# A change to a kernel

A Trainium2 kernel in Tile for eight cores. Each change is traced through the code before it is run; then its result is given, and at the end why.

## The inputs

From the reference program:

~~~python
D_MODEL = 1024
BATCH = 1
SEQ = 512
DEPTH = 2
SB_HEADS = 4
SB_HEAD_DIM = 128
SB_WIDTH = SB_HEADS * SB_HEAD_DIM
SB_BLOCK = 128
SSM_D_INNER = 3 * D_MODEL // 2
SSM_HEAD_DIM = 64
SSM_HEADS = SSM_D_INNER // SSM_HEAD_DIM
SSM_GROUPS = 8
SSM_STATE = 128
SSM_CONV = 4
SSM_CHUNK = 128
SSM_CONV_DIM = SSM_D_INNER + 2 * SSM_GROUPS * SSM_STATE
FFN_HIDDEN = 2816
NORM_EPS = 1e-6
DT_MIN = 1e-3
DT_MAX = 1e-1
IN_WIDTH = 3 * SB_WIDTH + SSM_D_INNER + SSM_CONV_DIM + SSM_HEADS + 2 * D_MODEL
IN_SPLITS = (
    SB_WIDTH,
    2 * SB_WIDTH,
    3 * SB_WIDTH,
    3 * SB_WIDTH + SSM_D_INNER,
    3 * SB_WIDTH + SSM_D_INNER + SSM_CONV_DIM,
    3 * SB_WIDTH + SSM_D_INNER + SSM_CONV_DIM + SSM_HEADS,
    3 * SB_WIDTH + SSM_D_INNER + SSM_CONV_DIM + SSM_HEADS + D_MODEL,
)
kernel_name = "hybrid_stickbreaking_mamba2_macaron"
_drawn_inputs = setup_float32
def setup_float32(seed: int = 0) -> dict:
    key = jax.random.key(0)
    ks = jax.random.split(key, 24)
    def dense(k, shape, fan_in):
        return jax.random.normal(k, shape, jnp.float32) * (fan_in ** -0.5)
    def gain(k, width):
        return 1.0 + 0.02 * jax.random.normal(k, (DEPTH, width), jnp.float32)
    dt = jnp.exp(jax.random.uniform(ks[8], (DEPTH, SSM_HEADS), jnp.float32,
                                    minval=math.log(DT_MIN), maxval=math.log(DT_MAX)))
    dt_bias = dt + jnp.log(-jnp.expm1(-dt))
    a_log = jnp.log(jax.random.uniform(ks[9], (DEPTH, SSM_HEADS), jnp.float32, minval=1.0, maxval=16.0))
    return {
        "x": jax.random.normal(ks[0], (BATCH, SEQ, D_MODEL), jnp.float32),
        "ffn1_norm": gain(ks[1], D_MODEL),
        "ffn1_w_up": dense(ks[2], (DEPTH, D_MODEL, 2 * FFN_HIDDEN), D_MODEL),
        "ffn1_w_down": dense(ks[3], (DEPTH, FFN_HIDDEN, D_MODEL), FFN_HIDDEN),
        "mix_norm": gain(ks[4], D_MODEL),
        "w_in": dense(ks[5], (DEPTH, D_MODEL, IN_WIDTH), D_MODEL),
        "conv_w": dense(ks[6], (DEPTH, SSM_CONV, SSM_CONV_DIM), SSM_CONV),
        "conv_b": 0.02 * jax.random.normal(ks[7], (DEPTH, SSM_CONV_DIM), jnp.float32),
        "dt_bias": dt_bias,
        "a_log": a_log,
        "d_skip": 1.0 + 0.02 * jax.random.normal(ks[10], (DEPTH, SSM_HEADS), jnp.float32),
        "ssm_norm": gain(ks[11], SSM_D_INNER),
        "w_branch_sb": dense(ks[12], (DEPTH, SB_WIDTH, D_MODEL), SB_WIDTH),
        "w_branch_ssm": dense(ks[13], (DEPTH, SSM_D_INNER, D_MODEL), SSM_D_INNER),
        "w_out": dense(ks[14], (DEPTH, D_MODEL, D_MODEL), D_MODEL),
        "ffn2_norm": gain(ks[15], D_MODEL),
        "ffn2_w_up": dense(ks[16], (DEPTH, D_MODEL, 2 * FFN_HIDDEN), D_MODEL),
        "ffn2_w_down": dense(ks[17], (DEPTH, FFN_HIDDEN, D_MODEL), FFN_HIDDEN),
        "final_norm": 1.0 + 0.02 * jax.random.normal(ks[18], (D_MODEL,), jnp.float32),
    }
def setup_float32(seed=0):
    import zlib
    import numpy as np
    out = dict(_drawn_inputs(seed))
    spreads = {}
    factors = {'ffn1_norm': 4.034,
     'conv_b': 2.958,
     'd_skip': 7.104,
     'ssm_norm': 4.299,
     'ffn2_norm': 5.583,
     'final_norm': 2.906}
    for name, (base, spread) in spreads.items():
        noise = np.random.default_rng([zlib.crc32(name.encode()), seed]).standard_normal(out[name].shape)
        drawn = base * np.exp(spread * noise) if base else spread * noise
        out[name] = __import__('jax').numpy.asarray(drawn.astype(out[name].dtype))
    for name, factor in factors.items():
        out[name] = (out[name] * factor).astype(out[name].dtype)
    return out
def setup_inputs():
    return {k: jnp.asarray(v).astype(jnp.bfloat16) for k, v in setup_float32(0).items()}
~~~

## The kernel

This version passes the check below.

~~~python
import ml_dtypes
import numpy as np
from concourse import mybir
import concourse.bass as bass
F32 = mybir.dt.float32
BF = mybir.dt.bfloat16
AF = mybir.ActivationFunctionType
OP = mybir.AluOpType
AX = mybir.AxisListType
ALL = ("core_a", "core_b", "hbm")
G = [list(range(8))]
HALF = 256
DH = 128 ** -0.5
TICK = 1 / 1950.0
HID = (118, 117, 117)
def input_shard_spec():
    return {
        "x": (None, None, ALL),
        "ffn1_norm": (None, ALL),
        "mix_norm": (None, ALL),
        "ffn2_norm": (None, ALL),
        "ffn1_w_down": (None, None, ALL),
        "ffn2_w_down": (None, None, ALL),
        "ssm_norm": (None, ALL),
        "dt_bias": (None, ALL),
        "a_log": (None, ALL),
        "d_skip": (None, ALL),
        "w_branch_sb": (None, None, ALL),
        "w_branch_ssm": (None, None, ALL),
        "final_norm": (ALL,),
        "w_out": (None, None, ALL),
    }
def constants():
    i = np.arange(128)
    ident = np.eye(128, dtype=np.float32)
    tri = (i[None, :] >= i[:, None]).astype(np.float32)
    after = (i[:, None] > i[None, :]).astype(np.float32)
    suf = -(i[:, None] >= i[None, :]).astype(np.float32)
    nt = (1.0 - tri) * -30000.0
    table = np.concatenate([ident, tri, suf, -np.ones((128, 128), np.float32), after, nt, nt, nt], axis=1)
    per_core = np.zeros((8, 128, 130), np.float32)
    for r in range(8):
        s = r % 2
        keep = (i[:, None] < 64 * s + np.arange(64)[None, :]).astype(np.float32)
        per_core[r, :, 0:64] = keep
        per_core[r, :, 64:128] = (1.0 - keep) * -30000.0
        per_core[r, :, 128] = DH * (1 - s)
        per_core[r, :, 129] = DH * s
    return table.astype(ml_dtypes.bfloat16), per_core
def kernel(tc, ins, outs):
    nc = tc.nc
    with (
        nc.allow_low_precision(reason="bf16 operands, float32 accumulation"),
        tc.sbuf_pool(name="cst", bufs=1) as cst,
        tc.sbuf_pool(name="wts", bufs=1) as wts,
        tc.sbuf_pool(name="wk", bufs=2) as wk,
        tc.psum_pool(name="ps", bufs=8) as psp,
    ):
        Kernel(tc, nc, ins, outs, cst, wts, wk, psp).run()
def flat(ap):
    return ap.rearrange("p a b -> p (a b)")
class Kernel:
    def __init__(self, tc, nc, ins, outs, cst, wts, wk, psp):
        self.tc, self.nc, self.ins, self.outs = tc, nc, ins, outs
        self.cst, self.wts, self.wk, self.psp = cst, wts, wk, psp
        self.sends = [0, 0]
        self.trigger = [None, None]
        self.before = [None, None]
        self.chores = []
        self.last_pool = None
        self.pe = 0.0
        self.loads = []
        self.early = 1000
    def psum(self):
        return self.psp.tile([128, 512], F32, name="ps", tag="ps", bufs=8)
    def t(self, shape, name, dtype=BF, bufs=None):
        if bufs is None:
            return self.wk.tile(shape, dtype, name=name, tag=name)
        return self.wk.tile(shape, dtype, name=name, tag=name, bufs=bufs)
    def mm(self, out, w, x, start, stop):
        n = 1
        for d in out.shape[1:]:
            n *= d
        self.pe += n * TICK
        self.nc.tensor.matmul(out, w, x, start=start, stop=stop)
    def act(self, out, in_, func, **kw):
        self.nc.scalar.activation(out, in_, func, **kw)
    def send(self, pieces, t, extra=False):
        stream = (t, 2 if extra else self.sends[t] % 2)
        if not extra:
            self.sends[t] += 1
            self.before[t] = self.trigger[t]
        with self.tc.collective(replica_groups=G, shared_outs=[d for d, _ in pieces], sems=len(pieces), stream=stream) as cc:
            prior = self.before[t]
            if prior is not None:
                dep = mybir.DependencyInfo(mybir.DependencyClass.NoSync, mybir.DependencyReason.DATA)
                self.tc.add_manual_dep(cc.barrier_signals[0], prior.ins.name, dep, reason="ready once the exchange before the last has landed")
            for sem, (dst, src) in zip(cc.sems, pieces):
                inc = cc.remote_dma_broadcast_einops(dst, src, remote_sem=sem, repeat="R p f -> S p R f")
                self.pool_next(cc.last_trigger)
                cc.wait_inc(sem, inc, acquire=[dst])
            self.trigger[t] = cc.last_trigger
    def pool_next(self, inst):
        if self.last_pool is not None:
            dep = mybir.DependencyInfo(mybir.DependencyClass.NoSync, mybir.DependencyReason.DATA)
            self.tc.add_manual_dep(inst.ins, self.last_pool.ins.name, dep, reason="GpSimd order")
        self.last_pool = inst
    def setup(self):
        nc, ins, cst = self.nc, self.ins, self.cst
        self.pid = nc.partition_id()
        table, per_core = constants()
        tab = nc.inline_tensor(table, name="ctab")
        pc = nc.inline_tensor(per_core, name="cpercore")
        self.xnat = cst.tile([128, 4, 128], BF, name="xnat")
        nc.sync.dma_start(out=self.xnat[:], in_=ins["x"][0].rearrange("(b p) d -> p b d", p=128))
        tb = cst.tile([128, 1024], BF, name="tb")
        nc.scalar.dma_start(out=tb[:, 0:128], in_=tab[:, 0:128])
        gc = cst.tile([128, 1], BF, name="gcol")
        nc.scalar.dma_start(out=gc[:], in_=ins["ffn1_norm"][0].unsqueeze(1))
        self.tab_rest = (tb[:, 128:1024], tab[:, 128:1024])
        self.pc = cst.tile([128, 130], F32, name="pc")
        self.pc_src = pc[bass.ds(self.pid, 1)].rearrange("o p f -> (o p) f")
        self.ones = cst.tile([128, HALF], BF, name="ones")
        nc.vector.memset(self.ones[:], 1.0)
        self.mhalf = cst.tile([128, 2], F32, name="mhalf")
        nc.vector.memset(self.mhalf[:], -0.5)
        self.ident, self.tri, self.suf, self.neg, self.after = (tb[:, 128 * i : 128 * i + 128] for i in range(5))
        self.negtri = tb[:, 640:1024]
        self.x = cst.tile([128, 512], F32, name="xres")
        self.g0 = cst.tile([128, 1], F32, name="g0")
        nc.vector.tensor_copy(self.g0[:], gc[:])
    def setup_late(self):
        nc = self.nc
        pcb = self.cst.tile([128, 128], BF, name="pcb")
        nc.vector.tensor_copy(pcb[:], self.pc[:, 0:128])
        self.keep, self.negmask = pcb[:, 0:64], pcb[:, 64:128]
    def load(self, out, in_):
        dma = self.nc.sync.dma_start(out=out, in_=in_)
        self.loads.append(dma)
        if len(self.loads) > 12:
            dep = mybir.DependencyInfo(mybir.DependencyClass.Sync, mybir.DependencyReason.DATA)
            self.tc.add_manual_dep(dma.ins, self.loads[-4 if len(self.loads) < self.early else -3].ins.name, dep, reason="few weight loads in flight")
    def load_ffn(self, pre, l):
        nc, ins, pid = self.nc, self.ins, self.pid
        wu = self.wts.tile([128, 8, 704], BF, name=f"wu_{pre}{l}", tag="wu", bufs=2)
        w = ins[pre + "_w_up"][l]
        for kk in range(4):
            for h in range(2):
                self.load(
                    out=wu[:, 2 * kk : 2 * kk + 2, 352 * h : 352 * h + 352],
                    in_=w[256 * kk : 256 * kk + 256, bass.ds(pid * 352 + 2816 * h, 352)].rearrange("(k p) c -> p k c", p=128),
                )
        wd = self.wts.tile([128, 8, 3, 128], BF, name=f"wd_{pre}{l}", tag="wd", bufs=2)
        d = ins[pre + "_w_down"][l].rearrange("(r q) c -> q r c", r=8)
        for kk in range(2):
            rr = slice(4 * kk, 4 * kk + 4)
            self.load(out=wd[0:117, rr], in_=d[0:351, rr].rearrange("(p i) r c -> p r i c", i=3))
        self.load(out=wd[117:118, :, 0, :], in_=d[351:352])
        return wu, wd
    def load_mix(self, l):
        nc, ins, pid = self.nc, self.ins, self.pid
        wi = self.wts.tile([128, 8, 1348], BF, name=f"wi{l}", tag="wi", bufs=1)
        w = ins["w_in"][l]
        hd = (pid // 2) * 128
        parts = [
            (256, pid * 192 + 3072, 256), (1088, pid * 3 + 6656, 3),
            (448, pid * 128 + 4608, 128), (576, pid * 128 + 5632, 128),
            (0, hd, 128), (128, hd + 512, 128), (960, hd + 1024, 128),
            (1091, pid * 192 + 1536, 256), (704, pid * 128 + 6680, 128), (832, pid * 128 + 7704, 128),
        ]
        for dst, src, n in parts:
            for kk in range(1 if n == 3 else 2):
                m = 8 if n == 3 else 4
                self.load(
                    out=wi[:, m * kk : m * kk + m, dst : dst + n],
                    in_=w[128 * m * kk : 128 * m * (kk + 1), bass.ds(src, n)].rearrange("(k p) c -> p k c", p=128),
                )
        wsb = self.wts.tile([128, 4, 128], BF, name=f"wsb{l}", tag="wsb")
        self.load(out=wsb[:], in_=ins["w_branch_sb"][l].rearrange("(h p) c -> p h c", p=128))
        wa = self.wts.tile([128, 8, 128], BF, name=f"wa{l}", tag="wa")
        if l == 0:
            self.wb = self.wts.tile([128, 2, 8, 128], BF, name="wb")
            nc.gpsimd.memset(self.wb[:], 0.0)
        wb = self.wb
        v = ins["w_branch_ssm"][l].rearrange("(r c) d -> c r d", c=192)
        for kk in range(2):
            self.load(out=wa[:, 4 * kk : 4 * kk + 4], in_=v[0:128, 4 * kk : 4 * kk + 4])
        self.load(out=wb[0:64, 0], in_=v[128:192])
        self.load(out=wb[64:128, 1], in_=v[128:192])
        wo = self.wts.tile([128, 8, 128], BF, name=f"wo{l}", tag="wo")
        for kk in range(2):
            self.load(out=wo[:, 4 * kk : 4 * kk + 4], in_=ins["w_out"][l, 512 * kk : 512 * kk + 512, :].rearrange("(k p) c -> p k c", p=128))
        return wi, wsb, wa, wb, wo
    def load_rows(self):
        nc, ins, pid = self.nc, self.ins, self.pid
        nc.sync.dma_start(out=self.tab_rest[0], in_=self.tab_rest[1])
        nc.sync.dma_start(out=self.pc[:], in_=self.pc_src)
        P = self.cst.tile([19, 512], BF, name="P")
        nc.vector.memset(P[:], 0.0)
        for i, n in enumerate(("ffn1_norm", "mix_norm", "ffn2_norm")):
            src = ins[n][:, :]
            nc.sync.dma_start(out=P[12 + 2 * i : 14 + 2 * i, 0:128], in_=src)
        nc.sync.dma_start(out=P[18:19, 0:128], in_=ins["final_norm"][:].unsqueeze(0))
        cw = ins["conv_w"][:, :, :].rearrange("l k c -> (l k) c")
        for lo, n, src in ((0, 8, cw), (8, 2, ins["conv_b"][:, :])):
            nc.gpsimd.dma_start(out=P[lo : lo + n, 0:192], in_=src[:, bass.ds(pid * 192, 192)])
            nc.gpsimd.dma_start(
                out=P[lo : lo + n, 256:512].rearrange("k (a c) -> k a c", a=2),
                in_=src[:, 1536:3584].rearrange("k (a c) -> k a c", a=2)[:, :, bass.ds(pid * 128, 128)],
            )
        nc.sync.dma_start(out=P[10:12, 0:192], in_=ins["ssm_norm"][:, :])
        row = self.cst.tile([128, 18], BF, name="row")
        for i, n in enumerate(("dt_bias", "a_log", "d_skip")):
            nc.sync.dma_start(out=row[:, 6 * i : 6 * i + 6], in_=ins[n][:, :].rearrange("l h -> (l h)").unsqueeze(0).to_broadcast([128, 6]))
        self.P, self.row = P, row
    def params(self):
        nc, P = self.nc, self.P
        ps = self.psum()
        for c in range(4):
            self.mm(ps[:, 19 * c : 19 * c + 19], P[:, 128 * c : 128 * c + 128], self.ident[0:19, 0:19], True, True)
        self.par = self.cst.tile([128, 4, 19], F32, name="par")
        nc.vector.tensor_copy(self.par[:], ps[:, 0:76].rearrange("p (a b) -> p a b", a=4))
        self.gain = [[self.par[:, 0, 12 + 2 * i + l : 13 + 2 * i + l] for i in range(3)] for l in range(2)]
        self.fn = self.par[:, 0, 18:19]
        self.parh = self.cst.tile([128, 4, 19], F32, name="parh")
        nc.vector.tensor_scalar(self.parh[:], self.par[:], 0.5, None, op0=OP.mult)
        n2 = self.cst.tile([128, 2], F32, name="norm2")
        for c in range(2):
            nc.vector.tensor_copy(n2[64 * c : 64 * c + 64, :], self.parh[0:64, 1, 10:12])
        self.norm2 = [n2[:, l : l + 1] for l in range(2)]
    def params_late(self):
        nc, row = self.nc, self.row
        self.setup_late()
        self.bc = self.cst.tile([128, 18], F32, name="bc")
        nc.vector.tensor_copy(self.bc[:], row[:])
        self.na = self.cst.tile([128, 6], F32, name="na")
        self.act(self.na[:], self.bc[:, 6:12], AF.Exp)
        nc.vector.tensor_scalar(self.na[:], self.na[:], -1.0, None, op0=OP.mult)
    def diag(self, out, cols, n):
        for k in range(n):
            self.chores.append(lambda k=k: self.act(out[:, k, :], self.ident, AF.Copy, scale=cols[:, k : k + 1]))
    def mix_taps(self, l):
        nc = self.nc
        dg = self.cst.tile([128, 4, 5, 128], BF, name=f"dg{l}")
        for c in range(4):
            self.diag(dg[:, c, 0:4, :], self.parh[:, c, 4 * l : 4 * l + 4], 4)
        self.diag(dg[:, :, 4, :], self.parh[:, :, 8 + l], 4)
        return dict(dg=dg, l=l, norm=self.parh[:, :, 10 + l : 11 + l])
    def mix_params(self, l, p):
        dI = self.cst.tile([128, 3, 128], BF, name=f"dI{l}")
        self.diag(dI[:], self.bc[:, 12 + 3 * l : 15 + 3 * l], 3)
        p.update(dtb=self.bc[:, 3 * l : 3 * l + 3], na=self.na[:, 3 * l : 3 * l + 3], dI=dI)
    def send_x(self, t, gain):
        nc = self.nc
        xs = self.x[:, HALF * t : HALF * t + HALF]
        m = self.t([128, 258], "xmsg")
        sq = self.t([128, HALF], "xsq")
        self.act(sq[:], xs, AF.Square)
        nc.vector.tensor_scalar(m[:, 0:HALF], xs, gain, None, op0=OP.mult)
        yield 0.9, 0
        ps = self.psum()
        for c in range(2):
            self.mm(ps[:, c : c + 1], sq[:, 128 * c : 128 * c + 128], self.ones[:, 0:1], True, True)
        self.act(m[:, 256:258], ps[:, 0:2], AF.Copy)
        g = self.t([128, 8, 258], "xg")
        self.send([(g[:], m[:])], t)
        return g
    def send_last(self, t, parts):
        nc = self.nc
        gs = []
        for c, (xb, sq) in enumerate(parts):
            m = self.t([128, 130], "lmsg")
            ps = self.psum()
            self.mm(ps[:, 0:128], xb[:], self.ident, True, True)
            self.mm(ps[:, 128:129], sq[:], self.ones[:, 0:1], True, True)
            nc.vector.tensor_copy(m[:, 0:129], ps[:, 0:129])
            g = self.t([128, 8, HALF], "hg", bufs=6)
            self.send([(g[:, :, 0:129], m[:, 0:129])], t, extra=c == 1)
            gs.append(g)
        yield 12.0 if t == 0 else 3.0
        for c, g in enumerate(gs):
            s = self.t([128, 2], "lsum", F32)
            nc.vector.tensor_reduce(s[:, 0:1], g[:, :, 128:129].rearrange("p r b -> p b r"), AX.X, OP.add)
            r = self.rsqrt(s[:, 0:1], 1.0 / 1024, "rs_l", 1)
            o = self.t([128, 8, 128], "oo")
            nc.vector.tensor_scalar(o[:, 0:6], g[:, 0:6, 0:128], r[:], None, op0=OP.mult)
            self.act(o[:, 6:8], g[:, 6:8, 0:128], AF.Copy, scale=r[:])
            lo = HALF * t + 128 * c
            (nc.sync, nc.scalar)[c].dma_start(out=self.outs[0][0, lo : lo + 128, :], in_=flat(o[:]))
    def norm_scale(self, g):
        nc = self.nc
        s = self.t([128, 2], "ssum", F32)
        nc.vector.tensor_reduce(s[:], g[:, :, 256:258].rearrange("p r b -> p b r"), AX.X, OP.add)
        return self.rsqrt(s[:], 1.0 / 1024, "rs_x")
    def rsqrt(self, s, scale, name, n=2):
        e = self.t([128, n], name + "e", F32)
        self.nc.vector.tensor_scalar(e[:], s, scale, 1e-6, op0=OP.mult, op1=OP.add)
        r = self.t([128, n], name, F32)
        self.pool_next(self.nc.gpsimd.tensor_tensor(r[:], e[:], self.mhalf[:, 0:n], op=OP.pow))
        return r
    def norm_diag(self, r):
        dgn = self.t([128, 2, 128], "dgn")
        for c in range(2):
            self.nc.vector.tensor_scalar(dgn[:, c, :], self.ident, r[:, c : c + 1], None, op0=OP.mult)
        return dgn
    def norm_row(self, dgn):
        ps = self.psum()
        for c in range(2):
            self.mm(ps[:, 128 * c : 128 * c + 128], self.ones[:, 0:128], dgn[:, c, :], True, True)
        rb = self.t([128, 1, HALF], "rb")
        self.act(rb[:, 0, :], ps[:, 0:HALF], AF.Copy)
        return rb
    def ffn(self, t, g, wu, wd, early=False, last=False):
        nc = self.nc
        r = self.norm_scale(g)
        dgn = self.norm_diag(r)
        h = self.t([128, 3, HALF], "hid")
        def gate(n, ps):
            gu = self.t([128, 2, HALF], "gu")
            nc.vector.tensor_tensor(gu[:n], ps[:n].rearrange("p (a b) -> p a b", a=2), rb[:n].to_broadcast([n, 2, HALF]), op=OP.mult)
            th = self.t([128, HALF], "silu")
            self.act(th[:n], gu[:n, 0, :], AF.Tanh, scale=0.5)
            return gu, th
        def product(i, n, gu, th):
            nc.vector.scalar_tensor_tensor(th[:n], th[:n], 1.0, gu[:n, 0, :], op0=OP.add, op1=OP.mult)
            nc.vector.tensor_tensor(h[:n, i, :], gu[:n, 1, :], th[:n], op=OP.mult)
        hg = [self.t([128, 8, HALF], "hg", bufs=6) for _ in range(3)]
        pss = []
        for i, n in enumerate(HID):
            ps = self.psum()
            pss.append(ps)
            for j in range(2):
                for k in range(8):
                    self.mm(ps[:n, HALF * j : HALF * j + HALF], wu[:, k, 352 * j + i : 352 * j + 352 : 3], g[:, k, 0:HALF], k == 0, k == 7)
                if (i, j) == ((0, 1) if early else (1, 0)):
                    rb = self.norm_row(dgn)
                    e0 = gate(HID[0], pss[0])
                if i == 2 and j == 0:
                    self.send([(hg[k][: HID[k]], h[: HID[k], k, :]) for k in range(2)], t)
                if j == 0:
                    yield 0.0
            if i == 1:
                e1 = gate(n, pss[1])
                product(0, HID[0], *e0)
                product(1, n, *e1)
            elif i == 2:
                product(2, n, *gate(n, pss[2]))
                yield 1.8, 0
                self.send([(hg[2][:n], h[:n, 2, :])], t, extra=True)
            if i < 2:
                yield 0.0
        if last:
            pq = [self.psum() for _ in range(2)]
        else:
            ps = self.psum()
        for i, n in enumerate(HID):
            yield (0.6, 0.0, 1.6)[i], 0
            if last and i == 2:
                break
            for c in range(2 if last else 0):
                for k in range(8):
                    self.mm(pq[c][:, 0:128], wd[:n, k, i, :], hg[i][:n, k, 128 * c : 128 * c + 128], i == 0 and k == 0, False)
            if last:
                continue
            for k in range(8):
                self.mm(ps[:, 0:HALF], wd[:n, k, i, :], hg[i][:n, k, :], i == 0 and k == 0, i == 2 and k == 7)
        if not last:
            self.add_x(t, ps[:, 0:HALF], 0.25)
            return
        parts = []
        for c in range(2):
            cs = slice(128 * c, 128 * c + 128)
            for k in range(8):
                self.mm(pq[c][:, 0:128], wd[: HID[2], k, 2, :], hg[2][: HID[2], k, cs], False, k == 7)
            xs = self.x[:, HALF * t + 128 * c : HALF * t + 128 * c + 128]
            nc.vector.scalar_tensor_tensor(xs, pq[c][:, 0:128], 0.25, xs, op0=OP.mult, op1=OP.add)
            xb = self.t([128, 128], "xsb")
            nc.vector.tensor_scalar(xb[:], xs, self.fn, None, op0=OP.mult)
            sq = self.t([128, 128], "lsq")
            self.act(sq[:], xs, AF.Square)
            parts.append((xb, sq))
        yield 0.7, 0
        yield from self.send_last(t, parts)
    def add_x(self, t, ps, scale):
        xs = self.x[:, HALF * t : HALF * t + HALF]
        self.nc.vector.scalar_tensor_tensor(xs, ps, scale, xs, op0=OP.mult, op1=OP.add)
    def mix_state(self, l):
        nc = self.nc
        raw = self.wk.tile([128, 4, 515], BF, name="raw", tag="raw", bufs=2)
        nc.gpsimd.memset(raw[:, :, 0:3], 0.0)
        qk = self.wk.tile([128, 2, 512], BF, name="qk", tag="qk", bufs=2)
        vn = self.wk.tile([128, 4, 128], BF, name="vn", tag="vn", bufs=2)
        return dict(raw=raw, qk=qk, vn=vn, st=None, sb=None, kv=False, end=False)
    def mixer(self, t, g, W, p, S):
        nc = self.nc
        wi = W[0]
        T0 = HALF * t
        r = self.norm_scale(g)
        dgn = self.norm_diag(r)
        def proj(ps, c0):
            for k in range(8):
                self.mm(ps, wi[:, k, c0 : c0 + 128], g[:, k, 0:HALF], k == 0, k == 7)
        def pair(c0, c1):
            ps = self.psum()
            proj(ps[:, 0:256], c0)
            yield 0.0
            proj(ps[:, 256:512], c1)
            return ps
        def scaled(dst, ps):
            nc.vector.tensor_tensor(dst, ps[:].rearrange("p (a b) -> p a b", a=2), rb[:].to_broadcast([128, 2, HALF]), op=OP.mult)
        raw = S["raw"]
        first = yield from pair(448, 576)
        yield 0.0
        ps = self.psum()
        proj(ps[:, 0:256], 256)
        rb = self.norm_row(dgn)
        scaled(raw[:, 2:4, 3 + T0 : 3 + T0 + HALF], first)
        yield 0.0
        proj(ps[:, 256:512], 384)
        scaled(raw[:, 0:2, 3 + T0 : 3 + T0 + HALF], ps)
        yield 0.0
        ps = yield from pair(0, 128)
        qk = S["qk"]
        scaled(qk[:, :, T0 : T0 + HALF], ps)
        q = self.t([128, 2, 64], "q")
        qv = qk[:, 0, T0 : T0 + HALF].rearrange("p (b i) -> p b i", b=2)
        nc.vector.tensor_scalar(q[:], qv[:, :, 0:64], self.pc[:, 128:129], None, op0=OP.mult)
        nc.vector.scalar_tensor_tensor(q[:], qv[:, :, 64:128], self.pc[:, 129:130], q[:], op0=OP.mult, op1=OP.add)
        yield 0.0
        dtr = self.t([128, 2, 3], "dtr", F32)
        zn = self.t([128, 2, 192], "zn")
        for c in range(2):
            ps = self.psum()
            for k in range(8):
                self.mm(ps[:, 0:323], g[:, k, 128 * c : 128 * c + 128], wi[:, k, 960:1283], k == 0, k == 7)
            rc = r[:, c : c + 1]
            nc.vector.scalar_tensor_tensor(dtr[:, c, :], ps[:, 128:131], rc, p["dtb"], op0=OP.mult, op1=OP.add)
            self.act(zn[:, c, :], ps[:, 131:323], AF.Copy, scale=rc)
            self.act(S["vn"][:, 2 * t + c, :], ps[:, 0:128], AF.Copy, scale=rc)
            if c == 0:
                yield 0.0
        sz = self.t([128, 2, 192], "sz")
        self.act(sz[:], zn[:], AF.Tanh, scale=0.5)
        nc.vector.scalar_tensor_tensor(sz[:], sz[:], 1.0, zn[:], op0=OP.add, op1=OP.mult)
        yield 0.0
        msg = self.t([128, 384], "ymsg")
        amsg = self.t([128, 128], "amsg")
        at = self.attention(t, q, S, amsg)
        dt = self.t([128, 2, 3], "dt", F32)
        self.act(dt[:], dtr[:], AF.Softplus)
        next(at)
        dA = self.t([128, 2, 3], "dA")
        nc.vector.tensor_tensor(dA[:], dt[:], p["na"].unsqueeze(1).to_broadcast([128, 2, 3]), op=OP.mult)
        yield 0.0
        S["kv"] = S["kv"] or t == 0
        while not S["kv"]:
            yield None
        xc = self.t([128, 4, HALF], "xc")
        def conv(i0):
            ps = self.psum()
            for i in range(i0, i0 + 2):
                o = ps[:, HALF * (i - i0) : HALF * (i - i0) + HALF]
                for k in range(4):
                    self.mm(o, p["dg"][:, i, k, :], raw[:, i, T0 + k : T0 + k + HALF], k == 0, False)
                self.mm(o, p["dg"][:, i, 4, :], self.ones[:], False, True)
            th = self.t([128, 512], "convth")
            self.act(th[:], ps[:], AF.Tanh)
            nc.vector.scalar_tensor_tensor(flat(xc[:, i0 : i0 + 2, :]), th[:], 1.0, ps[:], op0=OP.add, op1=OP.mult)
        conv(2)
        yield 0.0
        conv(0)
        yield 0.0, 0
        cps = self.psum()
        for i, m in enumerate((self.tri, self.neg, self.after)):
            self.mm(cps[:, 6 * i : 6 * i + 6], m, flat(dA[:]), True, True)
        nb = self.t([128, 2, 3], "ncum", F32)
        nc.vector.tensor_scalar(nb[:], cps[:, 0:6].rearrange("p (c h) -> p c h", c=2), -1.0, None, op0=OP.mult)
        ee = self.t([128, 3, 2, 3], "eend", F32)
        e18 = ee[:].rearrange("p k c h -> p (k c h)")
        self.act(e18[:, 0:6], cps[:, 0:6], AF.Exp)
        self.act(e18[:, 6:12], cps[:, 6:12], AF.Exp, scale=-1.0)
        self.act(e18[:, 12:18], cps[:, 12:18], AF.Exp)
        dec = self.t([128, 2, 3, 128], "dec")
        cps2 = []
        for c in range(2):
            cp = self.psum()
            cps2.append(cp)
            self.mm(cp[:, 0:384], self.ident, self.negtri, True, False)
            for h in range(3):
                self.mm(cp[:, 128 * h : 128 * h + 128], dA[:, c, h : h + 1].to_broadcast([128, 128]), self.tri, False, h == 2)
        yield 1.0, 0
        xp = self.psum()
        for c in range(2):
            cs = slice(128 * c, 128 * c + 128)
            self.mm(xp[:, 192 * c : 192 * c + 128], xc[:, 0, cs], self.ident, True, True)
            self.mm(xp[:, 192 * c + 128 : 192 * c + 192], xc[:, 1, cs], self.ident[:, 0:64], True, True)
        xb = self.t([128, 2, 3, 64], "xnat2")
        nc.vector.tensor_copy(xb[:].rearrange("p c h d -> p (c h d)"), xp[:, 0:384])
        bp = self.psum()
        cb = self.psum()
        for c in range(2):
            cs = slice(128 * c, 128 * c + 128)
            self.mm(bp[:, 128 * c : 128 * c + 128], xc[:, 2, cs], self.ident, True, True)
        for c in range(2):
            cs = slice(128 * c, 128 * c + 128)
            self.mm(cb[:, 128 * c : 128 * c + 128], xc[:, 2, cs], xc[:, 3, cs], True, True)
        bn = self.t([128, 2, 128], "bnat")
        nc.scalar.copy(flat(bn[:]), bp[:, 0:256])
        dte = self.t([128, 2, 3], "dte", F32)
        nc.vector.tensor_tensor(dte[:], dt[:], ee[:, 2], op=OP.mult)
        xe = self.t([128, 2, 3, 64], "xdte")
        nc.vector.tensor_tensor(xe[:], xb[:], dte[:].unsqueeze(3).to_broadcast([128, 2, 3, 64]), op=OP.mult)
        for c in range(2):
            for h in range(3):
                self.act(dec[:, c, h, :], cps2[c][:, 128 * h : 128 * h + 128], AF.Exp, bias=nb[:, c, h : h + 1])
        cbs = self.t([128, 2, 128], "cbs")
        nc.scalar.copy(flat(cbs[:]), cb[:, 0:256])
        yield 0.0, 0
        next(at)
        yield (0.6 if t == 0 else 0.2), 0
        while t == 1 and not S["end"]:
            yield None
        sp = self.psum()
        xd = self.t([128, 2, 3, 64], "xdt")
        gg = self.t([128, 2, 3, 128], "gg")
        def weigh():
            nc.vector.tensor_tensor(xd[:], xb[:], dt[:].unsqueeze(3).to_broadcast([128, 2, 3, 64]), op=OP.mult)
            for c in range(2):
                nc.vector.tensor_tensor(gg[:, c], dec[:, c], cbs[:, c, :].unsqueeze(1).to_broadcast([128, 3, 128]), op=OP.mult)
        states = [S["sb"]]
        for c in range(2 - t):
            self.mm(sp[:, 192 * c : 192 * c + 192], bn[:, c, :], xe[:, c].rearrange("p h d -> p (h d)"), True, True)
            st = self.t([128, 3, 64], "state", F32, bufs=4)
            spv = sp[:, 192 * c : 192 * c + 192].rearrange("p (h d) -> p h d", h=3)
            if S["st"] is None:
                nc.vector.tensor_copy(st[:], spv)
            else:
                for h in range(3):
                    nc.vector.scalar_tensor_tensor(st[:, h, :], S["st"][:, h, :], ee[:, 1, c, h : h + 1], spv[:, h, :], op0=OP.mult, op1=OP.add)
            sb = self.t([128, 3, 64], "stateb", bufs=4)
            nc.vector.tensor_copy(sb[:], st[:])
            S["st"], S["sb"] = st, sb
            states.append(sb)
            if c == 0:
                weigh()
        S["end"] = True
        yield 1.4, 0
        ip = self.psum()
        yi = self.t([128, 2, 3, 64], "yinter")
        c0 = 1 if states[0] is None else 0
        for c in range(c0, 2):
            self.mm(ip[:, 192 * c : 192 * c + 192], xc[:, 3, 128 * c : 128 * c + 128], flat(states[c][:]), True, True)
        nc.vector.tensor_tensor(
            yi[:, c0:], ip[:, 192 * c0 : 384].rearrange("p (c h d) -> p c h d", h=3, d=64),
            ee[:, 0, c0:].unsqueeze(3).to_broadcast([128, 2 - c0, 3, 64]), op=OP.mult,
        )
        yp = self.psum()
        for c in range(2):
            for h in range(3):
                o = yp[:, 192 * c + 64 * h : 192 * c + 64 * h + 64]
                self.mm(o, p["dI"][:, h, :], xb[:, c, h, :], True, False)
                self.mm(o, gg[:, c, h, :], xd[:, c, h, :], False, True)
        y1 = self.t([128, 2, 192], "y1")
        if c0:
            nc.vector.tensor_copy(y1[:, 0], yp[:, 0:192])
        nc.vector.tensor_tensor(flat(y1[:, c0:]), yp[:, 192 * c0 : 384], yi[:, c0:].rearrange("p c h d -> p (c h d)"), op=OP.add)
        y2 = self.t([128, 2, 192], "y2")
        nc.vector.tensor_tensor(y2[:], y1[:], sz[:], op=OP.mult)
        sq = self.t([128, 2, 192], "ysq")
        ms = self.t([128, 2], "yms", F32)
        for c in range(2):
            self.act(sq[:, c], y2[:, c], AF.Square, accum_out=ms[:, c : c + 1])
        yield 0.9, 0
        r2 = self.rsqrt(ms[:], 0.25 / 192, "rs_y")
        dgy = self.norm_diag(r2)
        next(at)
        ya = self.t([128, 8, 128], "ya")
        self.send([(ya[:], amsg[:])], t)
        yield 0.0
        ps = yield from pair(704, 832)
        gs = self.t([128, 2, HALF], "gu")
        scaled(gs[:], ps)
        gt = self.t([128, 512], "gate")
        self.act(gt[:], flat(gs[:]), AF.Tanh, scale=0.5)
        yield 0.8, 0
        next(at)
        yt = self.psum()
        for c in range(2):
            self.mm(yt[:, 128 * c : 128 * c + 128], y2[:, c, 0:128], dgy[:, c, :], True, True)
            self.mm(yt[64 * c : 64 * c + 64, 256:384], y2[:, c, 128:192], dgy[:, c, :], True, True)
        nc.vector.tensor_scalar(msg[:, 0:256], yt[:, 0:256], p["norm"][:, 0], None, op0=OP.mult)
        nc.vector.tensor_scalar(msg[:, 256:384], yt[:, 256:384], self.norm2[p["l"]], None, op0=OP.mult)
        y = self.t([128, 8, 384], "yg")
        yield 0.7, 0
        self.send([(y[:], msg[:])], t, extra=True)
        yield from self.mix_out(t, y, ya, gt, W)
    def attention(self, t, q, S, msg):
        nc = self.nc
        nj = 2 * t + 2
        col, cols = {}, 0
        for j in range(nj):
            b0 = max(j - 2 * t, 0)
            for b in range(b0, 2):
                col[j, b] = cols
                cols += 64
        qk, vn = S["qk"], S["vn"]
        def scores(ps, j, stop):
            b0 = max(j - 2 * t, 0)
            self.mm(ps[:, col[j, b0] : col[j, b0] + 64 * (2 - b0)], qk[:, 1, 128 * j : 128 * j + 128], flat(q[:, b0:2, :]), True, stop)
        zp = self.psum()
        for j in range(nj):
            scores(zp, j, True)
        lk = self.t([128, 448], "at_lk")
        self.act(lk[:, :cols], zp[:, :cols], AF.Softplus)
        for b in range(2):
            d = col[2 * t + b, b]
            nc.vector.tensor_tensor(lk[:, d : d + 64], lk[:, d : d + 64], self.keep, op=OP.mult)
        yield
        tp = self.psum()
        for j in range(nj):
            b0 = max(j - 2 * t, 0)
            scores(tp, j, False)
            if j >= 2 * t:
                c = col[j, b0]
                self.mm(tp[:, c : c + 64], self.ident, self.negmask, False, False)
            for jj in range(j, nj):
                c0 = max(jj - 2 * t, 0)
                w = 64 * (2 - c0)
                self.mm(tp[:, col[j, c0] : col[j, c0] + w], self.suf if jj == j else self.neg, lk[:, col[jj, c0] : col[jj, c0] + w], False, jj == nj - 1)
        w = self.t([128, 448], "at_w")
        self.act(w[:, :cols], tp[:, :cols], AF.Exp)
        yield
        yp = self.psum()
        for j in range(nj):
            b0 = max(j - 2 * t, 0)
            n = 64 * (2 - b0)
            self.mm(yp[:, 64 * b0 : 128], vn[:, j, :], w[:, col[j, b0] : col[j, b0] + n], j == 0, j == nj - 1)
        nc.scalar.copy(msg[:], yp[:, 0:128])
        yield
        yield
    def mix_out(self, t, y, ya, gt, W):
        nc = self.nc
        _, wsb, wa, wb, wo = W
        yield 1.0, 0
        pa = self.psum()
        pv = pa[:, 0:256].rearrange("p (b s i) -> p b s i", b=2, s=2)
        for s in range(2):
            for h in range(4):
                self.mm(pv[:, :, s, :], wsb[:, h, :], ya[:, 2 * h + s, :].rearrange("p (b i) -> p b i", b=2), h == 0, h == 3)
        m1 = self.t([128, HALF], "m1")
        nc.vector.scalar_tensor_tensor(m1[:], gt[:, 0:256], 1.0, pa[:, 0:256], op0=OP.add, op1=OP.mult)
        yield 3.4, 0
        pb = self.psum()
        for r in range(8):
            self.mm(pb[:, 0:256], wa[:, r, :], y[:, r, 0:256], r == 0, False)
        for r in range(8):
            for c in range(2):
                self.mm(pb[:, 128 * c : 128 * c + 128], wb[:, c, r, :], y[:, r, 256:384], False, r == 7 and c == 1)
        m2 = self.t([128, HALF], "m2", F32, bufs=1)
        nc.vector.scalar_tensor_tensor(m2[:], gt[:, 256:512], 1.0, pb[:, 0:256], op0=OP.add, op1=OP.mult)
        m = self.t([128, HALF], "mmsg")
        nc.vector.tensor_tensor(m[:], m1[:], m2[:], op=OP.add)
        r = self.t([128, 8, HALF], "hg", bufs=6)
        yield 0.9, 0
        self.send([(r[:], m[:])], t)
        yield 3.1, 0
        ps = self.psum()
        for k in range(8):
            self.mm(ps[:, 0:HALF], wo[:, k, :], r[:, k, :], k == 0, k == 7)
        self.add_x(t, ps[:, 0:HALF], 0.5)
    def stream(self, t):
        nc = self.nc
        ps = self.psum()
        for c in range(2):
            self.mm(ps[:, 128 * c : 128 * c + 128], self.xnat[:, 2 * t + c, :], self.ident, True, True)
        nc.vector.tensor_copy(self.x[:, HALF * t : HALF * t + HALF], ps[:, 0:HALF])
        g = yield from self.send_x(t, self.g0[:])
        yield 3.0
        if t == 1:
            self.params()
            self.W["p", 0] = self.mix_taps(0)
        for l in range(2):
            if l:
                yield 3.0
            yield from self.ffn(t, g, *self.W["ffn1", l], early=(t, l) == (0, 0))
            g = yield from self.send_x(t, self.gain[l][1])
            yield 3.0
            if t == 0:
                if l == 0:
                    self.params_late()
                self.mix_params(l, self.W["p", l])
                self.W["S", l] = self.mix_state(l)
            else:
                while ("S", l) not in self.W:
                    yield None
            yield from self.mixer(t, g, self.W["mix", l], self.W["p", l], self.W["S", l])
            if t == 1 and l == 0:
                self.W["p", 1] = self.mix_taps(1)
                self.W["mix", 1] = self.load_mix(1)
                self.W["ffn2", 1] = self.load_ffn("ffn2", 1)
            g = yield from self.send_x(t, self.gain[l][2])
            yield 3.0
            yield from self.ffn(t, g, *self.W["ffn2", l], early=True, last=l == 1)
            if l == 0:
                g = yield from self.send_x(t, self.gain[1][0])
    def run(self):
        nc = self.nc
        self.setup()
        W = self.W = {}
        W["ffn1", 0] = self.load_ffn("ffn1", 0)
        self.load_rows()
        W["mix", 0] = self.load_mix(0)
        self.early = len(self.loads)
        W["ffn2", 0] = self.load_ffn("ffn2", 0)
        W["ffn1", 1] = self.load_ffn("ffn1", 1)
        E = mybir.EngineType
        with self.tc.manual_schedule(engines={E.PE, E.Activation, E.DVE}):
            gens = {t: self.stream(t) for t in range(2)}
            ready = {0: 0.0, 1: 0.0}
            now = 0.0
            last = 0
            level = {0: 2, 1: 2}
            while gens:
                t = min(gens, key=lambda i: (max(ready[i], now), level[i], i != last, i))
                last = t
                start = max(ready[t], now)
                self.pe = 0.0
                try:
                    lat = next(gens[t])
                except StopIteration:
                    del gens[t]
                    continue
                lat, level[t] = lat if isinstance(lat, tuple) else (lat, 2)
                if lat is None:
                    other = 1 - t
                    ready[t] = max(ready[other], now) + 0.01
                    continue
                for chore in self.chores[:2]:
                    chore()
                del self.chores[:2]
                now = start + self.pe
                fr = gens[t]
                while getattr(fr, 'gi_yieldfrom', None) is not None:
                    fr = fr.gi_yieldfrom
                print('SEG', t, round(start,2), round(now,2), lat, fr.gi_code.co_name, fr.gi_frame.f_lineno, nc.next_id() if hasattr(nc,'next_id') else '', file=__import__('sys').stderr)
                ready[t] = now + lat
~~~

## The check

Each version is built for the chip and then run in the instruction-level simulator with its race detector on. The run must end, and the outputs must be finite and agree with the reference within bounds. A version can fail by a data race, a semaphore race, a deadlock, NaN or inf, wrong values, a read of memory that it has not written, or a refusal by the build. The simulator fills memory that was never written with NaN and refuses most reads of bytes that still belong to an earlier tile. Tile gives a tile its slot at its first write; tiles of one tag take their slots in the order in which the code first writes them, while other ready work may be reordered; a deadlock over slots is found when the kernel is built.

## Change 1, to the kernel above

~~~diff
--- before.py
+++ after.py
@@ -335,13 +335,16 @@
                 if (i, j) == ((0, 1) if early else (1, 0)):
                     rb = self.norm_row(dgn)
                     e0 = gate(HID[0], pss[0])
-                if i == 2 and j == 0:
+                    if early:
+                        product(0, HID[0], *e0)
+                if (i, j) == ((1, 1) if early else (2, 0)):
                     self.send([(hg[k][: HID[k]], h[: HID[k], k, :]) for k in range(2)], t)
                 if j == 0:
                     yield 0.0
             if i == 1:
                 e1 = gate(n, pss[1])
-                product(0, HID[0], *e0)
+                if not early:
+                    product(0, HID[0], *e0)
                 product(1, n, *e1)
             elif i == 2:
                 product(2, n, *gate(n, pss[2]))
~~~

### Trace

1. The diff, in order.
 - Hunk part one: under `early`, `product(0, HID[0], *e0)` moves to just after `e0 = gate(...)`. It touches tag `silu` (`th`), tag `gu`, and `h[:118, 0, :]` of tag `hid`.
 - Part two: the guard on the two-piece `self.send` becomes `(1, 1) if early else (2, 0)`. It touches `h[:, 0:2, :]` as source, `hg[0]` and `hg[1]` as destinations, and stream `sends[t]`.
 - Part three: the old `product(0, ...)` runs only when `early` is false.

2. The early product. At (i, j) = (0, 1), `pss[0]` holds both halves, 0:256 and 256:512, each closed by `k == 7`. `rb = self.norm_row(dgn)` comes before `gate`, so `gu` and `th` are written before `product` reads them. Operands are bf16 SBUF tiles on VectorE, with partitions 0 to 117 for all, so the start quadrants agree. `th[:n]` is updated in place by one instruction, and the next VectorE instruction reads it; Tile orders that pair. Is product 0 now run twice, or never? With `early` true it runs once at (0, 1); the branch at i = 1 skips it. With `early` false, the (1, 0) branch makes `e0` and i = 1 runs the product. One execution each way.

3. Slots of `gu` and `silu`, two each. Early: `e0` takes one and is finished before `e1` is made, so fewer are live at once than before. No wait for a slot is added here.

4. Which calls take the new path? `stream` passes `early=(t, l) == (0, 0)` for ffn1, and `early=True` for every ffn2. The first is ffn1 of t = 0, l = 0, which is also the first `ffn` to fill a `hid` tile in emission order, unless stream 1's ffn1 gets ahead.

5. The moved send, by hand with `early` true:
 - i = 0, j = 0: matmuls, yield. j = 1: matmuls, `gate`, product 0 writes `h[:118, 0, :]`. The send guard compares (0, 1) with (1, 1): no. Then `yield 0.0`.
 - i = 1, j = 0: matmuls, guard false, yield. j = 1: matmuls, and the guard is true. The send is emitted with `(hg[k][: HID[k]], h[: HID[k], k, :]) for k in range(2)`: sources `h[:118, 0, :]` and `h[:117, 1, :]`.
 - The j loop then ends, and `if i == 1:` emits `e1 = gate(n, pss[1])` and `product(1, n, *e1)`.
 Who writes `h[:117, 1, :]` before that send? The only writer of `h` is `nc.vector.tensor_tensor(h[:n, i, :], ...)` inside `product`. Before this point it has run with i = 0 only. The guard sits inside the j loop, and product 1 sits after that loop, so the read precedes the write in the code.

6. Could ordering rescue it? Tile derives dependencies from the traced order. The send's read of `h[:117, 1, :]` is recorded first, so product 1 becomes a write after that read and waits for the source to be free. No edge makes the send wait for product 1. The tile already has its slot from product 0's write, so slot assignment does not delay the send either. In the former position, (2, 0), both products at i = 1 were already emitted; the new position loses that.

7. What lies in those bytes? `h` is `self.t([128, 3, HALF], "hid")`, two slots of 3·256·2 = 1536 bytes per partition. For the first tile in a fresh slot, bytes 512 to 1023 have had no writer. In later early calls, such as ffn2, the slot was used by an earlier `hid` tile and those bytes belong to it. Either way the piece is not this tile's data. In a fresh slot the content is NaN: it would be broadcast to `hg[1]`, enter `self.mm(ps[:, 0:HALF], wd[:n, k, i, :], hg[i][:n, k, :], ...)`, and reach `self.x`.

8. Non-early path: (2, 0) keeps the old point, where products 0 and 1 both precede the send. The third piece, `h[:n, 2, :]`, is sent after product 2 in both cases. The moved send still precedes the `extra` send of the same t, so the stream sequence and the count of `sends[t]` keep their shape. Does product 1 waiting on the send close a cycle? The send needs only product 0, the `hg` slots and the previous exchange; none of these needs product 1 of the same call.

9. Weighing: the read of `h[:117, 1, :]` ahead of its only writer occurs on every schedule, in the first early call. The NaN that follows is its consequence and could be the form in which it is reported; the cause is a read of unwritten bytes, expected to be met first.

Verdict before the run: it reads memory that it has not written, or goes out of bounds (chance of passing: 3 in 100).

### Result

The version read memory that it had not written, or went out of bounds.

~~~text
concourse.bass_interp.WorkerFailure: Worker process crashed during simulation: 1 (exit code 1), 2 (exit code 1), 3 (exit code 1), 4 (exit code 1), 5 (exit code 1), 6 (exit code 1), 7 (exit code 1), 8 (exit code 1)
Worker 1 raised RuntimeError: Attempt to read data for sbuf tensor hid_266 (id: 37) accessed memory that's uninitialized
(The other workers' errors are in this exception's `raised`, and on stderr.)
~~~

## Trying a fix

Steps 5 to 7 found it: `hid_266` in the message of worker 1 is the `hid` tile `h`, whose piece `h[:117, 1, :]` is sent before `product(1, n, *e1)`. The early send has to follow that product; the end of the `i == 1` branch is the first such place.

~~~diff
--- before.py
+++ after.py
@@ -338,5 +338,5 @@
                     if early:
                         product(0, HID[0], *e0)
-                if (i, j) == ((1, 1) if early else (2, 0)):
+                if not early and (i, j) == (2, 0):
                     self.send([(hg[k][: HID[k]], h[: HID[k], k, :]) for k in range(2)], t)
                 if j == 0:
@@ -347,4 +347,6 @@
                     product(0, HID[0], *e0)
                 product(1, n, *e1)
+                if early:
+                    self.send([(hg[k][: HID[k]], h[: HID[k], k, :]) for k in range(2)], t)
             elif i == 2:
                 product(2, n, *gate(n, pss[2]))
~~~

Both sources of the two-piece send are now written before it is traced, so each read waits for its product. Each call still sends the pair once, ahead of the `extra` piece. The new risk is order: the send stands ahead of one yield, so on GpSimd and in the six `hg` slots it can pass work of the other stream. It needs only earlier products and freed slots, so a cycle is unlikely. Chance of passing: 88 in 100.

The patched version passed the check.

The pass bears out the cause and shows no deadlock or race from the earlier send; the patched version was not run on a chip. The patch cures the fault and keeps both aims, giving up only the send's place ahead of product 1. The old `(2, 0)` point would also stand after both products; that version was not run. The forecast's "needs only earlier products and freed slots" is false: `send` also adds edges to `self.before[t]` and `last_pool`.

## Why change 1 failed

Tile takes dependencies from traced order, so a send waits only for writes that stand before it in the code. Before the change the guard `i == 2 and j == 0` placed the send after both products.

A chip would compute wrong values too (not run): the code orders the broadcast before the write, so stale bytes would enter `hg[1]` and the down projection.

The trace in hindsight. The forecast of the trace was right. Step 5 decided it by running the loops by hand, and step 6 by showing that the traced order cannot rescue the send; both hold. Step 8's list of what the send needs is too short: it leaves out the edge to `last_pool` that `pool_next` adds. That edge leads to a GpSimd instruction traced earlier, so it does not make the send wait for product 1. The result settles step 9's choice between an unwritten read and a later NaN: the read is reported. Step 7's account of later early calls, where an older tile's bytes would stand there, was not reached by the failing run.

To carry over. When a send is moved earlier in an unrolled loop nest, check for each piece that the statement writing it is traced before the send, noting whether that statement stands inside the inner loop or after it.
